# Forward pass of a two-layer hybrid network over 256 tokens

A Trainium2 kernel in Tile, and a series of changes to it. Each change is traced through the code, then its result is given.

Two token generators, one for each block of 128 rows, walk through feed-forward, convolution, attention and state-space stages, and `Sched` interleaves them with small spawned helpers. `Weights` streams weight units by DMA into raw tiles and makes slot tiles from them, in slots that are shared with the activations of the mixers, and `block` takes those units by an index in stored order. `mm3` multiplies high and low parts of inputs and weights on TensorE into PSUM banks; ScalarE and VectorE evacuate the banks, and GpSimd computes the `pow` behind each reciprocal root. Python lambdas over dictionaries such as `f["mdone"]` decide when an instruction is issued, and Tile derives the semaphores from the order in which instructions touch each tile. A read that is issued before its write, or a write issued before an older value has been read, is therefore carried out in that order.

## The inputs

The reference program's inputs, by name, type and shape:

~~~text
x: float32 [1, 256, 1024]
ffn_norm_pre: float32 [2, 2, 1024]
ffn_norm_post: float32 [2, 2, 1024]
ffn_w_gate_up: float32 [2, 2, 1024, 5632]
ffn_w_down: float32 [2, 2, 2816, 1024]
mix_norm_pre: float32 [2, 1024]
mix_norm_post: float32 [2, 1024]
conv_w_in: float32 [1, 1024, 2048]
conv_b_in: float32 [1, 2048]
conv_w_dw: float32 [1, 31, 1024]
conv_b_dw: float32 [1, 1024]
conv_ln_g: float32 [1, 1024]
conv_ln_b: float32 [1, 1024]
conv_w_out: float32 [1, 1024, 1024]
conv_b_out: float32 [1, 1024]
kv_norm: float32 [1024]
w_kv: float32 [1024, 2048]
attn_w_q: float32 [1, 1024, 1024]
attn_w_o: float32 [1, 1024, 1024]
even_mix_norm_2: float32 [1, 1024]
even_w_in_2: float32 [1, 1024, 4640]
na_q_norm_2: float32 [1, 64]
na_k_norm_2: float32 [1, 64]
na_rel_bias_2: float32 [1, 8, 15, 31]
ssd_conv_w_2: float32 [1, 4, 2048]
ssd_conv_b_2: float32 [1, 2048]
ssd_dt_bias_2: float32 [1, 2, 16]
ssd_A_log_2: float32 [1, 2, 16]
ssd_D_2: float32 [1, 16]
ssd_out_norm_2: float32 [1, 1024]
even_w_out_2: float32 [1, 1536, 1024]
odd_mix_norm_2: float32 [1, 1024]
odd_w_qkv_2: float32 [1, 1024, 1536]
gqa_q_norm_2: float32 [1, 64]
gqa_k_norm_2: float32 [1, 64]
odd_w_out_2: float32 [1, 1024, 1024]
ffn_norm_2: float32 [2, 1024]
ffn_w13_2: float32 [2, 1024, 5632]
ffn_w2_2: float32 [2, 2816, 1024]
~~~

## The kernel

This version passes the check below. Parts that the changes do not touch are left out, as marked.

~~~python
from collections import deque
from contextlib import ExitStack
import concourse.bass as bass
import concourse.tile as tile
from concourse import mybir
F32 = mybir.dt.float32
F32R = mybir.dt.float32r
AF = mybir.ActivationFunctionType
OP = mybir.AluOpType
AX = mybir.AxisListType.X
P = 128
D = 1024
NJ = 11
NEG = -1e30
RMS_EPS = 1e-6
LN_EPS = 1e-5
TAPS = 31
PE_TAPS = (14, 15, 15, 16)
SLOTS = 12
RAW = 3
LEAD = 5
LAG = 6
WARM = 8
COLS = {}
# ... lines 25 to 30 left out
NCOL = _n
ROWS = {n: i for i, n in enumerate(("post00", "mixp0", "post01", "post10", "mixp1", "post11",
                                    "bin0", "bin1", "bout", "dskip"))}
SMALL = {"dtb": (0, 32), "alog": (32, 32), "gqn": (64, 64), "gkn": (128, 64)}
CONST = {}
# ... lines 36 to 39 left out
NCONST = _n
class Model:
    GRAIN = 128
    def __init__(self):
        self.free = dict.fromkeys(("PE", "ACT", "DVE", "POOL", "DMA"), 0.0)
        self.keys = {}
        self.mem = {}
    def bind(self, ap, key):
        self.keys[ap.tensor.name] = key
# ... lines 49 to 60 left out
    def ready(self, aps, eng=None):
        t = 0.0
        for ap in aps:
            m, cs = self.cells(ap)
            for c in cs:
                w = m.get(c)
                if w:
                    t = max(t, w[0] + (0.13 if w[1] != eng else 0.0))
        return t
# ... lines 70 to 99 left out
def _size(ap):
    n = 1
    for s in ap.shape[1:]:
        n *= s
    return n
class Engine:
    def __init__(self, model, name, real):
        self.model, self.name, self.real = model, name, real
    def __getattr__(self, method):
        f = getattr(self.real, method)
        def call(*args, **kw):
            r = f(*args, **kw)
            isap = lambda v: hasattr(v, "tensor") and hasattr(v, "ap")
            outs = [args[0]] + [v for k, v in kw.items() if k == "accum_out" and isap(v)]
            ins = [v for v in args[1:] if isap(v)] + [v for k, v in kw.items() if k != "accum_out" and isap(v)]
            c = self.cost(method, args, kw, outs, ins)
            if method == "dma_start":
                self.model.op("DMA", outs, ins, c, 2.0)
            else:
                self.model.op(self.name, outs, ins, c)
            return r
# ... lines 121 to 144 left out
    def __init__(self, f):
        self.f = f
    def __call__(self):
        return self.f()
class Sched:
    def __init__(self, model, pump):
        self.m = model
        self.tasks = []
        self.pump = pump
        self.turn = 0
    def spawn(self, gen, prio=1):
        self.tasks.append([gen, prio, None, None, 0, False])
    def run(self):
# ... lines 158 to 186 left out
class Weights:
# ... lines 188 to 199 left out
    def add(self, ap, n):
        base = 2 * len(self.units)
        for i in range(n):
            self.units.append(ap[i])
        return base
    def loads(self, n=RAW):
        b = self.b
        while self.dma < len(self.units) and self.dma < self.split // 2 + n:
            r = b.tile(b.rawp, [P, 2048], f"raw{self.dma % RAW}")
# ... lines 209 to 216 left out
    def pump(self, force):
        b = self.b
        m = b.m
        while True:
# ... lines 221 to 230 left out
            t = b.tile(b.slots, [P, 2, 1024], name, F32R)
# ... lines 232 to 241 left out
    def ready(self, h):
        self.req = max(self.req, h + 1)
        return h < self.split
    def get(self, h, i):
        t = self.slot[h][1]
        return t[:, 0, i * 512:i * 512 + 512], t[:, 1, i * 512:i * 512 + 512]
    def done(self, h, n=1):
        self.left[h] -= n
        if self.left[h] == 0:
            self.give(self.slot.pop(h)[0])
    def give(self, name):
        if self.asked:
            self.asked -= 1
            self.taken.append(name)
        else:
            self.free.append(name)
    def ask(self, n):
        for _ in range(n):
            if self.free:
                self.taken.append(self.free.pop())
            else:
                self.asked += 1
    def have(self, n):
        return len(self.taken) >= n
    def take(self):
        return self.taken.popleft()
BUFS = {"w": (512, 10), "v": (256, 8), "x": (260, 2)}
class Body:
    def __init__(self, ctx, tc, a, out, stop=None):
        self.tc, self.nc, self.a, self.out, self.stop = tc, tc.nc, a, out, stop
        nc = tc.nc
        pool = lambda n, **k: ctx.enter_context(tc.tile_pool(name=n, bufs=1, **k))
# ... lines 274 to 297 left out
    def tile(self, pool, shape, tag, dt=F32):
        t = pool.tile(shape, dt, name=tag, tag=tag, bufs=1)
        self.m.bind(t, ("s", tag))
        return t
    def solo(self, shape, tag, dt=F32):
        return self.tile(self.one, shape, tag, dt)
    def need(self, *aps):
        return When(lambda: self.m.ready(aps))
    def later(self, eng, backlog):
        return When(lambda: self.m.free[eng] - backlog)
    def pick(self, kind, n, lock):
        names = [(kind, i) for i in range(n) if (kind, i) not in self.locked]
        assert names, kind
        fresh = [k for k in names if self.stamp.get(k, (-1, 0))[0] != self.S.turn]
        def key(k):
            cells = self.m.mem.get(k if kind == "b" else ("s", f"{k[0]}{k[1]}"), {})
            return max([max(c[0], c[2]) for c in cells.values()] or [0.0])
        k = min(fresh, key=key) if fresh else min(names, key=lambda k: self.stamp[k][1])
# ... lines 316 to 319 left out
        return k
    def room(self, kind, n=1):
        total, keep = (8, 2) if kind == "b" else (BUFS[kind][1], kind != "x")
        return total - sum(1 for k in self.locked if k[0] == kind) - keep >= n
    def buf(self, kind, shape, dt=F32, lock=False):
        k = self.pick(kind, BUFS[kind][1], lock)
        return self.tile(self.wk, shape, f"{k[0]}{k[1]}", dt)
    def hold(self, kind, shape, dt=F32):
        return self.buf(kind, shape, dt, True)
    def bank(self, shape=None, lock=False):
        k = self.pick("b", 8, lock)
        t = self.psum.tile(shape or [P, 512], F32, name=f"bank{k[1]}", tag=f"bank{k[1]}", bufs=1)
        self.m.bind(t, k)
        return t
    def drop(self, *tiles):
        for t in tiles:
            k = self.m.keys[t.tensor.name]
            self.locked.remove(k if k[0] == "b" else (k[1][0], int(k[1][1:])))
    def holdbank(self, shape=None):
        return self.bank(shape, True)
    def col(self, name, i=0):
        c = COLS[name] + i
        return self.cols[:, c:c + 1]
    def const(self, name, w=P):
        c = CONST[name]
        return self.consts[:, c:c + w]
# ... lines 346 to 377 left out
    def loadrow(self):
        if self.nrow < len(self.rowq):
            n = self.rowq[self.nrow]
            t = self.rowbuf[self.nrow % 2]
            self.dma.dma_start(t, self.a["rows"][ROWS[n]:ROWS[n] + 1].to_broadcast([P, D]))
            self.rows[n] = t
            self.rowleft[n] = 1 if n == "dskip" else 2
            self.nrow += 1
    def rowdone(self, n):
        self.rowleft[n] -= 1
        if self.rowleft[n] == 0:
            assert self.nrow < 2 or self.rowq.index(n) == self.nrow - 2
            self.loadrow()
    def transpose(self, out, in_):
        self.pe.transpose(out, in_, self.ident[:in_.shape[0], :in_.shape[0]])
    def mm3(self, ps, xh, xl, wh, wl, start, stop):
        mm = self.pe.matmul
        mm(ps, xh, wh, start=start, stop=False)
        mm(ps, xh, wl, start=False, stop=False)
        mm(ps, xl, wh, start=False, stop=stop)
    def rsqrt(self, dst, src):
        n = _size(src)
        self.pool.tensor_tensor(dst, src, self.mhalf[:, :n], op=OP.pow)
    def stat(self, shape, tag):
        n = self.stats[tag] = self.stats.get(tag, 0) + 1
        return self.tile(self.one, shape, f"{tag}_{n % 6}")
    def sumsq(self, src, ss, scale):
        j = self.solo([P, 512], "junk")
        self.act.activation(j[:, :_size(src)], src, AF.Square, scale=scale, accum_out=ss)
    def rstd2(self, ss, eps, tag):
        v = self.stat([P, 2], tag)
        self.dve.tensor_scalar(v[:, 0:1], ss[:, 0:1], ss[:, 1:2], eps, op0=OP.add, op1=OP.add)
        self.rsqrt(v[:, 1:2], v[:, 0:1])
        return v[:, 1:2]
    def block(self, t, h, tiles):
        W = self.W
        yield (lambda: (t or self.pos[0] - self.pos[1] < LAG) and W.ready(h),
               lambda: self.m.ready([W.slot[h][1]] + [v for x in tiles for v in x[1:3]]), "gemm")
        for i, (ps, xh, xl, s, e) in enumerate(tiles):
            wh, wl = W.get(h, i)
            self.mm3(ps, xh, xl, wh, wl, s, e)
        W.done(h)
        self.pos[t] = h + 1
    def chunk(self, t, h, ps, xh, xl, n=8):
        for q in range(n // 2):
            yield from self.block(t, h + q, [(ps, xh[:, t, k], xl[:, t, k], k == 0, k == n - 1)
                                             for k in (2 * q, 2 * q + 1)])
    def wout(self, t, h, acc, k0, nk, total, xh, xl):
        for k in range(nk):
            yield from self.block(t, h + k, [(acc[n], xh[:, t, k], xl[:, t, k], k0 + k == 0, k0 + k == total - 1)
                                             for n in range(2)])
    def banks(self, n, shape=None):
        yield lambda: self.room("b", n)
        return [self.holdbank(shape) for _ in range(n)]
    def hilo(self, t, tr, k0, gains):
        for g, hi, lo in gains:
            for i in range(4):
                self.act.activation(hi[:, t, k0 + i], tr[:, i], AF.Copy, scale=self.col(g, k0 + i))
        for g, hi, lo in gains:
            for i in range(4):
                self.dve.scalar_tensor_tensor(lo[:, t, k0 + i], tr[:, i], self.col(g, k0 + i), hi[:, t, k0 + i],
                                              op0=OP.mult, op1=OP.subtract)
    def split(self, src, hi, lo):
        self.act.activation(hi, src, AF.Copy)
        self.dve.tensor_sub(lo, src, hi)
    def xT(self, t, gains):
        self.phase[t] += 1
        for n in range(2):
            yield self.need(self.X[:, t, n * 512:n * 512 + 512])
            tr = self.bank([P, 4, P])
            for i in range(4):
                self.transpose(tr[:, i], self.X[:, t, (4 * n + i) * P:(4 * n + i + 1) * P])
            self.hilo(t, tr, 4 * n, gains)
    def prestats(self, t):
        ss = self.stat([P, 2], "ss")
        for n in range(2):
            self.sumsq(self.X[:, t, n * 512:n * 512 + 512], ss[:, n:n + 1], 1 / 32)
        return self.rstd2(ss, RMS_EPS, "pre")
# ... lines 456 to 484 left out
    def resid(self, t, acc):
        yield self.need(*acc)
        for n in range(2):
            x = self.X[:, t, n * 512:n * 512 + 512]
            self.dve.tensor_add(x, x, acc[n])
        self.drop(*acc)
    def ffn(self, t, base, rs):
        f, ht = self.f, self.hts[t]
        acc = None
        f["hn"][t] = 0
        def down(j):
            yield lambda: f["hn"][t] > j
            h = base + 6 * j + (8 if j < NJ - 1 else 4)
            for i in range(2):
                yield from self.block(t, h + i, [(acc[n], ht[j % 2][:, 0, i], ht[j % 2][:, 1, i],
                                                  j == 0 and i == 0, j == NJ - 1 and i == 1) for n in range(2)])
        for j in range(NJ):
            up, = yield from self.banks(1)
            yield from self.chunk(t, base + (0 if j == 0 else 6 * j - 2), up, self.xh, self.xl)
            yield lambda: self.room("v", 2)
            sg = self.buf("v", [P, 256])
            hh = self.hold("v", [P, 256])
            self.act.activation(sg, up[:, :256], AF.Silu, scale=rs)
            self.dve.scalar_tensor_tensor(hh, up[:, 256:], rs, sg, op0=OP.mult, op1=OP.mult)
            self.drop(up)
            self.S.spawn(self.put_h(t, j, hh), 0)
            if j == 1:
                acc = yield from self.banks(2)
            if j:
                yield from down(j - 1)
        yield from down(NJ - 1)
        return acc
    def put_h(self, t, j, hh):
        ht = self.hts[t]
        yield self.need(hh)
        tr = self.bank([P, 2, P])
        for i in range(2):
            self.transpose(tr[:, i], hh[:, i * P:(i + 1) * P])
        self.split(tr, ht[j % 2][:, 0], ht[j % 2][:, 1])
        self.drop(hh)
        self.f["hn"][t] += 1
    def slotset(self, t, key, n, make):
        f, W = self.f, self.W
        if t == 0:
            W.ask(n)
            yield lambda: W.have(n)
            f[key] = [W.take() for _ in range(n)]
            make(f[key])
        else:
            yield lambda: key in f
    def giveback(self, key):
        for s in self.f[key]:
            self.W.give(s)
    def conv(self, t, base, rs):
        f = self.f
        def make(sl):
            f["uT"] = [self.tile(self.slots, [P, 4, TAPS - 1 + 256], sl[i]) for i in range(2)]
# ... lines 542 to 544 left out
            f["bin"] = self.tile(self.slots, [P, 2, D], sl[2])
# ... lines 546 to 555 left out
            f["taps"] = set()
            self.S.spawn(self.diags(), 1)
            self.S.spawn(self.taps_dve(), 0)
            self.S.spawn(self.taps_pe(), 3)
        yield from self.slotset(t, "cslots", 6, make)
        f["cacc"][t] = yield from self.banks(2, [P, 4, P])
        for j in range(4):
# ... lines 563 to 572 left out
            self.dve.tensor_mul(u, ag[:, :256], sg)
            self.S.spawn(self.put_uT(t, j, u), 0)
        yield lambda: f["cdone"][t] == 8
        acc = f["cacc"][t]
# ... lines 577 to 587 left out
        yield self.need(mv)
        ln = [self.hold("w", [P, 512]) for _ in range(2)]
        for n in range(2):
            self.act.activation(ln[n], flat(acc[n]), AF.Identity, scale=mv[:, 2:3], bias=mv[:, 3:4])
        self.drop(*acc)
        for n in range(2):
            yield self.need(ln[n])
            tr = self.bank([P, 4, P])
            for i in range(4):
                self.transpose(tr[:, i], ln[n][:, i * P:(i + 1) * P])
            self.drop(ln[n])
            s = self.buf("w", [P, 4, P])
            for i in range(4):
                k = 4 * n + i
                self.act.activation(s[:, i], tr[:, i], AF.Silu, scale=self.col("lng", k), bias=self.col("lnb", k))
            hi = self.xh[:, t, 4 * n:4 * n + 4]
            self.dve.tensor_copy(hi, s)
            self.dve.tensor_sub(self.xl[:, t, 4 * n:4 * n + 4], s, hi)
        if t == 1:
            self.giveback("cslots")
        out = yield from self.banks(2)
        yield from self.wout(t, base + 16, out, 0, 8, 8, self.xh, self.xl)
        return out
    def put_uT(self, t, j, u):
        f = self.f
        yield self.need(u)
        tr = self.bank([P, 2, P])
        for i in range(2):
            self.transpose(tr[:, i], u[:, i * P:(i + 1) * P])
        self.drop(u)
        for i in range(2):
            c = 2 * j + i
            self.act.activation(f["uT"][c // 4][:, c % 4, TAPS - 1 + t * P:TAPS - 1 + t * P + P], tr[:, i], AF.Copy)
        f["un"][j] += 1
    def diags(self):
        f = self.f
        for c in range(8):
            if c >= 3:
                yield lambda: f["pe"][c - 3]
            n = PE_TAPS[c // 2]
            dg = self.tile(self.slots, [P, n, P], f["dslots"][c % 3])
            for k in range(n):
                if k % 3 == 0:
                    yield self.later("ACT", 0.5)
                self.act.activation(dg[:, k], self.ident, AF.Copy, scale=self.col("wdw", c * TAPS + k))
            f["diag"][c] = dg
    def taps_dve(self):
        f = self.f
        for j in range(4):
            yield lambda: f["un"][j] == 2 and self.room("v", 3)
            u = [f["uT"][(2 * j + i) // 4][:, (2 * j + i) % 4] for i in range(2)]
            yield self.need(*u)
            r = [self.hold("v", [P, 256]) for _ in range(2)]
            for k in range(PE_TAPS[j], TAPS):
                for i in range(2):
                    c = 2 * j + i
                    w = self.col("wdw", c * TAPS + k)
                    if k == PE_TAPS[j]:
                        self.dve.tensor_scalar(r[i], u[i][:, k:k + 256], w, self.col("bdw", c), op0=OP.mult, op1=OP.add)
                    else:
                        self.dve.scalar_tensor_tensor(r[i], u[i][:, k:k + 256], w, r[i], op0=OP.mult, op1=OP.add)
                if (k - PE_TAPS[j]) % 2:
                    yield self.later("DVE", 2.5)
            f["cr"][j] = r
            for t in range(2):
                self.S.spawn(self.combine(j, t), 0)
    def taps_pe(self):
        f = self.f
        def tap(t, c, k):
            u, dg = f["uT"][c // 4][:, c % 4], f["diag"][c][:, k]
            yield (None, self.need(u, dg), "gemm")
            self.pe.matmul(f["cacc"][t][c // 4][:, c % 4], u[:, t * P + k:t * P + k + P], dg,
                           start=c % 4 == 0 and k == 0, stop=False, skip_group_check=True)
        for j in range(4):
            yield lambda: f["un"][j] == 2 and 2 * j in f["diag"]
            if j < 3:
                order = [(t, c, k) for c in (2 * j, 2 * j + 1) for k in range(PE_TAPS[j]) for t in range(2)]
            else:
                order = [(t, c, k) for t in range(2) for c in (6, 7) for k in range(PE_TAPS[j])]
            for t, c, k in order:
                if c not in f["diag"]:
                    yield lambda: c in f["diag"]
                yield from tap(t, c, k)
                if k == PE_TAPS[j] - 1:
                    if t == 1:
                        f["pe"][c] = 1
                    if c % 2:
                        f["taps"].add((j, t))
    def combine(self, j, t):
        f = self.f
        r = f["cr"][j]
        yield (lambda: (j, t) in f["taps"], self.need(*r))
        for i in range(2):
            c = 2 * j + i
            f["cdone"][t] += 1
            self.pe.matmul(f["cacc"][t][c // 4][:, c % 4], r[i][:, t * P:(t + 1) * P], self.ident,
                           start=False, stop=f["cdone"][t] in (4, 8), skip_group_check=True)
        f["cl"][j] += 1
        if f["cl"][j] == 2:
            self.drop(*r)
    def moba(self, t, base, rs):
        f = self.f
        def make(sl):
            f["kT"] = self.tile(self.slots, [P, 2, 8, P], sl[0])
            f["qT"] = self.tile(self.slots, [P, 2, 8, P], sl[1])
            f["v"] = self.tile(self.slots, [P, 2, D], sl[2])
            f["mdone"] = {}
            f["mattn"] = [0, 0]
        yield from self.slotset(t, "mslots", 3, make)
        rq = self.stat([P, 1], "rq")
        self.dve.tensor_scalar_mul(rq, rs, 128 ** -0.5)
        for i, (kind, c) in enumerate((("q", 0), ("q", 1), ("k", 0), ("v", 0), ("k", 1), ("v", 1))):
            ps, = yield from self.banks(1)
            hi, lo = (self.xh, self.xl) if kind == "q" else (f["kvh"], f["kvl"])
            yield from self.chunk(t, base + 4 * i, ps, hi, lo)
            if kind == "v":
                self.act.activation(f["v"][:, t, c * 512:c * 512 + 512], ps, AF.Copy, scale=rs)
                f["mdone"]["v", t, c] = True
                self.S.spawn(self.moba_attn(t, c), 0)
            else:
                yield lambda: self.room("w", 1)
                tok = self.hold("w", [P, 512])
                self.act.activation(tok, ps, AF.Copy, scale=rq if kind == "q" else rs)
                self.S.spawn(self.put_T(t, tok, f[kind + "T"], c, (kind, t, c)), 0)
            self.drop(ps)
        yield lambda: f["mattn"][t] == 2
        if t == 1:
            self.giveback("mslots")
        out = yield from self.banks(2)
        yield from self.wout(t, base + 24, out, 0, 8, 8, self.xh, self.xl)
        return out
    def put_T(self, t, tok, dst, c, key):
        yield self.need(tok)
        tr = self.bank([P, 4, P])
        for i in range(4):
            self.transpose(tr[:, i], tok[:, i * P:(i + 1) * P])
        self.drop(tok)
        self.dve.tensor_copy(dst[:, t, 4 * c:4 * c + 4], tr)
        self.f["mdone"][key] = True
    def moba_attn(self, t, c):
        f = self.f
        nd = self.const("nd", 256)
        nk = t + 1
        hpg = 4 // nk
        v, kT, qT = f["v"], f["kT"], f["qT"]
        wants = [("q", t, c)] + [(n, i, c) for n in "kv" for i in range(nk)]
        yield (lambda: all(w in f["mdone"] for w in wants) and self.room("b", 1))
        oT = self.holdbank([P, 4, P])
        prob = {}
        def score(g):
            h0 = 4 * c + g * hpg
            ps = self.bank([P, hpg, nk, P])
            for i in range(hpg):
                self.pe.matmul(ps[:, i], qT[:, t, h0 + i], kT[:, 0:nk, h0 + i], start=True, stop=True)
            s = prob[g] = self.hold("w", [P, hpg, nk * P])
            for i in range(hpg):
                self.dve.scalar_tensor_tensor(s[:, i], nd[:, 256 - nk * P:256], 2.0 ** -(h0 + i + 1),
                                              ps[:, i].rearrange("p a b -> p (a b)"), op0=OP.mult, op1=OP.add)
            st = self.stat([P, 3, 4], "sm")
            self.dve.tensor_reduce(st[:, 0, :hpg], s, op=OP.max, axis=AX, negate=True)
            for i in range(hpg):
                self.act.activation(s[:, i], s[:, i], AF.Exp, bias=st[:, 0, i:i + 1], accum_out=st[:, 1, i:i + 1])
            self.dve.reciprocal(st[:, 2, :hpg], st[:, 1, :hpg])
            for i in range(hpg):
                self.dve.tensor_scalar_mul(s[:, i], s[:, i], st[:, 2, i:i + 1])
        yield (lambda: self.room("w", 3), self.need(qT[:, t, 4 * c:4 * c + 4], kT[:, t, 4 * c:4 * c + 4]))
        score(0)
        for g in range(nk):
            if g + 1 < nk:
                yield lambda: self.room("w", 2)
                score(g + 1)
            s = prob.pop(g)
            yield self.need(s)
            tr = self.bank([P, hpg, nk, P])
            for i in range(hpg):
                for k in range(nk):
                    self.transpose(tr[:, i, k], s[:, i, k * P:(k + 1) * P])
            self.drop(s)
            pt = self.hold("w", [P, hpg, nk, P])
            self.act.activation(pt, tr, AF.Copy)
            yield self.need(pt, v[:, 0:nk, 512 * c:512 * c + 512])
            for i in range(hpg):
                h = 4 * c + g * hpg + i
                for k in range(nk):
                    self.pe.matmul(oT[:, h % 4], v[:, k, h * P:(h + 1) * P], pt[:, i, k], start=(k == 0), stop=(k == nk - 1))
            self.drop(pt)
        self.split(oT, self.xh[:, t, 4 * c:4 * c + 4], self.xl[:, t, 4 * c:4 * c + 4])
        self.drop(oT)
        f["mattn"][t] += 1
    def headnorm(self, tok, nh):
        st = self.stat([P, 2, 8], "hn")
        self.headstats(tok, nh, st, 0.125, RMS_EPS)
        yield self.need(st)
        v = tok.rearrange("p (h d) -> p h d", h=nh)
        self.dve.tensor_mul(v, v, st[:, 1, :nh].unsqueeze(2).to_broadcast([P, nh, 64]))
    def na_qk(self, t, tok, dst, gain):
        yield (lambda: self.room("w", 1), self.need(tok))
        yield from self.headnorm(tok, 8)
        yield self.need(tok)
        tr = self.bank([P, 4, P])
        for i in range(4):
            self.transpose(tr[:, i], tok[:, i * P:(i + 1) * P])
        self.drop(tok)
        self.act.activation(dst[:, t], tr, AF.Copy, scale=self.col(gain))
        self.f["naqk"] += 1
    def even(self, t, base, rs):
        f, W = self.f, self.W
        def make(sl):
            qk = self.tile(self.slots, [P, 2, 2, 4, P], sl[0])
            f["naqT"], f["nakT"] = qk[:, 0], qk[:, 1]
            vo = self.tile(self.slots, [P, 2, 2, 512], sl[1])
            f["nav"], f["nao"] = vo[:, 0], vo[:, 1]
            f["naqk"] = f["nadone"] = f["naexp"] = f["qkv"] = f["zdone"] = f["xsn"] = 0
            f["ydone"] = set()
            f["ers"] = {}
            bias = [self.tile(self.slots, [P, 4, 6, 64], s) for s in sl[2:4]]
            for i in range(2):
                self.dma.dma_start(bias[i], self.a["nabias"][:, 4 * i:4 * i + 4])
            f["nab"] = bias
        yield from self.slotset(t, "es", 4, make)
        f["ers"][t] = rs
        for c in range(3):
            ps, = yield from self.banks(1)
            yield from self.chunk(t, base + 4 * c, ps, self.xh, self.xl)
            if c == 2:
                self.act.activation(f["nav"][:, t], ps, AF.Copy, scale=rs)
            else:
                yield lambda: self.room("w", 2)
                tok = self.hold("w", [P, 512])
                self.act.activation(tok, ps, AF.Copy, scale=rs)
                self.S.spawn(self.na_qk(t, tok, f["naqT" if c == 0 else "nakT"], "naq" if c == 0 else "nak"), 0)
            self.drop(ps)
        f["qkv"] += 1
        if t == 0:
            yield lambda: f["qkv"] == 2
            f["nao_bank"] = yield from self.banks(2)
            for i in range(2):
                self.S.spawn(self.na(i), 0)
            yield from self.xbc(base + 12)
            self.pos = [base + 28, base + 28]
            f["xbcdone"] = True
        else:
            yield lambda: "xbcdone" in f
        yield lambda: f["nadone"] == 2
        if "zs" not in f:
            f["zs"] = self.tile(self.slots, [P, 2, D], f["es"][1])
# ... lines 834 to 851 left out
    def na(self, t):
# ... lines 853 to 902 left out
        if "nah" not in f:
            nh = self.tile(self.slots, [P, 2, 2, 4, P], f["es"][0], F32R)
# ... lines 905 to 910 left out
    def xbc(self, h0):
# ... lines 912 to 919 left out
        bct = self.tile(self.slots, [P, 2, 4, 256], sl[0])
        f["BT"], f["CT"] = bct[:, 0], bct[:, 1]
        f["xf"] = self.tile(self.slots, [P, 8, 256], sl[1])
        f["xs"] = self.tile(self.slots, [P, 2, D], sl[2])
# ... lines 924 to 936 left out
        for k in range(8):
            for n, (i, x) in enumerate(((0, self.xh), (1, self.xh), (0, self.xl))):
                mm(ps, wh[:, i, k], x[:, :, k], start=(k == 0 and n == 0), stop=(k == 7 and n == 2))
        self.drop(wh)
        dr = self.hold("v", [32, 256])
        self.dve.tensor_copy(dr, ps)
        self.S.spawn(self.ssd(dr), 0)
        for c in range(4):
            bk = yield from self.banks(2, [P, 2, 256])
            for q in range(4):
# ... lines 947 to 957 left out
                W.done(h, 2)
            self.S.spawn(self.xconv(c, bk, rb), 0)
    def xconv(self, c, bk, rb):
        f = self.f
# ... lines 962 to 999 left out
    def ssd(self, dr):
# ... lines 1001 to 1009 left out
        V = self.hold("w", [P, 8, 2, 32])
        E = self.hold("w", [P, 512])
# ... lines 1012 to 1020 left out
        A = E[:, 384:416]
# ... lines 1022 to 1063 left out
        f["scb"] = [self.tile(self.slots, [P, 2, 6, P], s) for s in f["es"][2:4]]
# ... lines 1065 to 1092 left out
        items = [(2 * b + i, d, c) for b in range(2) for c in range(2) for i in range(2) for d in range(2)]
        self.S.spawn(self.seg(items), 0)
        self.S.spawn(self.segmul(items), 0)
        self.S.spawn(self.sprep(), 0)
        Y = None
        for n, (g, d, c) in enumerate(items):
            b = g // 2
            if n % 4 == 0:
                Y, = yield from self.banks(1, [P, 2, 4, 64])
# ... lines 1102 to 1123 left out
            if n % 4 == 3:
                self.S.spawn(self.ysum(b, c, Y), 0)
        self.drop(E, *mk, *f["sB"][0], *f["sB"][1])
    def seg(self, items):
        f = self.f
        ac = f["sac"]
        for n, (g, d, c) in enumerate(items):
            yield lambda: n - f["sused"] < 3 and self.room("w", 1)
            yield self.later("ACT", 0.3)
# ... lines 1133 to 1144 left out
    def segmul(self, items):
        f = self.f
        for n, (g, d, c) in enumerate(items):
            yield (lambda: n in f["segs"], lambda: self.m.ready([f["segs"][n]]))
            s = f["segs"].pop(n)
            self.dve.tensor_tensor(s, s, f["scb"][g // 2][:, g % 2, 2 * d + c].unsqueeze(1).to_broadcast([P, 4, P]), op=OP.mult)
            f["segm"][n] = s
    def sprep(self):
# ... lines 1153 to 1155 left out
        for b in range(2):
            for c in range(2):
                h = slice(8 * b, 8 * b + 8)
                q = slice(512 * b, 512 * b + 512)
                yield (lambda: f["xsn"] >= 4 * b + 4, self.need(f["xs"][:, :, q]))
                for k, (i, sc, d) in enumerate(((3, c, 0), (1, 1 - c, 1 - c), (3, c, 1))):
                    yield lambda: self.room("w", 1)
                    yield self.later("DVE", 2.5)
# ... lines 1164 to 1171 left out
    def ysum(self, b, c, bank):
        f = self.f
        yield self.need(bank)
        y = f["y"][:, b, c]
        self.dve.tensor_add(y, y, bank.rearrange("p a h d -> p (a h d)"))
        self.drop(bank)
        f["ydone"].add((b, c))
# ... lines 1179 to 1210 left out
    def rope_tables(self, rt):
        cos = self.const("cos", 64).rearrange("p (t d) -> p t d", t=2)
        sin = self.const("sin", 64).rearrange("p (t d) -> p t d", t=2)
        for k, n in enumerate(("gqn", "gkn")):
            g = self.srow[:, SMALL[n][0]:SMALL[n][0] + 64].rearrange("p (d two) -> p d two", two=2)
            tab = rt[:, k].rearrange("p (t i d) -> p t i d", t=2, i=4)
            for t in range(2):
                for i, (gi, w) in enumerate(((0, cos), (1, sin), (0, sin), (1, cos))):
                    self.dve.tensor_mul(tab[:, t, i], w[:, t], g[:, :, gi])
            self.f[n] = tab
    def headstats(self, tok, nh, st, scale, eps):
        sq = self.buf("w", [P, 512])
        self.act.activation(sq[:, :nh * 64], tok, AF.Square, scale=scale)
        self.dve.tensor_reduce(st[:, 0, :nh], sq[:, :nh * 64].rearrange("p (h d) -> p h d", h=nh), op=OP.add, axis=AX)
        self.dve.tensor_scalar_add(st[:, 0, :nh], st[:, 0, :nh], eps)
        self.rsqrt(st[:, 1, :nh], st[:, 0, :nh])
# ... lines 1227 to 1260 left out
    def odd(self, t, base, rs):
        f, W = self.f, self.W
        def make(sl):
            f["oqT"] = self.tile(self.slots, [P, 2, 8, P], sl[0])
            kv = self.tile(self.slots, [P, 2, D], sl[1])
            f["okT"] = kv[:, 0].rearrange("p (t h d) -> p t h d", t=2, h=4)
            f["ov"] = kv[:, 1, :512].rearrange("p (t d) -> p t d", t=2)
            f["oo"] = self.tile(self.slots, [P, 2, D], sl[2])
            f["oq"] = {}
            f["okn"] = 0
            f["on"] = [0, 0]
            self.rope_tables(kv[:, 1, 512:].rearrange("p (a b) -> p a b", a=2))
        yield from self.slotset(t, "os", 3, make)
        for c in range(3):
# ... lines 1275 to 1278 left out
            if c == 0:
                self.act.activation(tok[:, :256], ps[:, :256], AF.Copy, scale=rs)
                self.act.activation(f["ov"][:, t], ps[:, 256:], AF.Copy, scale=rs)
                self.S.spawn(self.odd_k(t, tok), 0)
            else:
                self.act.activation(tok, ps, AF.Copy, scale=rs)
                self.S.spawn(self.odd_q(t, tok, c - 1), 0)
                self.S.spawn(self.odd_attn(t, c - 1), (2 * t + c - 1) * 0.1)
            self.drop(ps)
        acc = None
# ... lines 1289 to 1301 left out
    def odd_attn(self, t, c):
# ... lines 1303 to 1306 left out
        for u in range(2):
# ... lines 1308 to 1327 left out
            for i in range(2):
# ... lines 1329 to 1337 left out
                for j in range(2):
                    h = 4 * u + i + 2 * j
                    kv = 2 * c + u
                    for k in range(2):
                        self.pe.matmul(o[:, h * 64:h * 64 + 64], pt[:, j, k], f["ov"][:, k, kv * 64:kv * 64 + 64],
                                       start=(k == 0), stop=(k == 1))
                self.drop(pt)
# ... lines 1345 to 1350 left out
    def token(self, t):
        f, B = self.f, self.base
        g = lambda n: [(n, self.xh, self.xl)]
        def fin(n):
            if self.stop == n:
                self.dma.dma_start(self.out[0, t * P:(t + 1) * P], self.X[:, t])
                return True
        yield from self.xT(t, g("pre00"))
        rs = self.prestats(t)
        for l in range(2):
# ... lines 1361 to 1369 left out
            else:
                def make(sl):
                    f["kvh"] = self.tile(self.slots, [P, 2, 8, P], sl[0], F32R)
                    f["kvl"] = self.tile(self.slots, [P, 2, 8, P], sl[1], F32R)
# ... lines 1374 to 1394 left out
            rs = self.prestats(t)
            acc = yield from (self.odd if l else self.even)(t, B[mix], rs)
            yield from self.resid(t, acc)
            if fin(mix):
                return
            yield from self.xT(t, g(f"ffn{l}"))
            rs = self.prestats(t)
            acc = yield from self.ffn(t, B[f"g{l}"], rs)
            yield from self.resid(t, acc)
            if l == 0 and fin("g0"):
                return
        for n in range(2):
            c = slice(n * 512, n * 512 + 512)
            self.dma.dma_start(self.out[0, t * P:(t + 1) * P, c], self.X[:, t, c])
    def run(self):
        a = self.a
        self.base = {}
        for n, w, c in (("f00", "wf0", 33), ("m0", "wconv", 12), ("f01", "wf1", 33), ("f10", "wf2", 33),
                        ("m1", "wattn", 16), ("f11", "wf3", 33), ("even", "weven", 24), ("g0", "wg0", 33),
                        ("odd", "wodd", 10), ("g1", "wg1", 33)):
            self.base[n] = self.W.add(a[w], c)
            if n == self.stop:
                break
        self.start()
        self.S.spawn(self.token(0), 1)
        self.S.spawn(self.token(1), lambda: 0.95 if self.phase[0] > self.phase[1] else 2)
        self.S.run()
def body(tc, a, out, stop=None):
    with ExitStack() as ctx:
        Body(ctx, tc, a, out, stop).run()
def _layout(i):
    import numpy as np
    f = lambda v: np.asarray(v)
    z = {k: f(v) for k, v in i.items()}
    o = {"x": z["x"].reshape(256, D)}
    def chunks(w, order=None):
        kk, n = w.shape
        c = w.reshape(kk // 512, 4, P, n // 512, 512).transpose(3, 0, 2, 1, 4)
        return c.reshape(-1, P, 2048)
    def kmajor(w):
        kk, n = w.shape
        c = w.reshape(kk // 256, 2, P, n // 512, 512).transpose(0, 2, 1, 3, 4)
        return c.reshape(-1, P, 2048)
    def pairs(w):
        kk, n = w.shape
        return w.reshape(kk, 2, n // 512, 256).transpose(0, 2, 1, 3).reshape(kk, n)
    def ffn(up, down):
        u = chunks(pairs(up)).reshape(NJ, 2, P, 2048)
        d = kmajor(down).reshape(NJ, 1, P, 2048)
        parts = [u[0]]
        for j in range(1, NJ):
            parts += [u[j], d[j - 1]]
        parts.append(d[NJ - 1])
        return np.concatenate(parts)
    for n, (l, s) in enumerate(((0, 0), (0, 1), (1, 0), (1, 1))):
        o[f"wf{n}"] = ffn(z["ffn_w_gate_up"][l, s], z["ffn_w_down"][l, s])
    o["wconv"] = np.concatenate([chunks(pairs(z["conv_w_in"][0])), kmajor(z["conv_w_out"][0])])
    kv = z["w_kv"]
    o["wattn"] = np.concatenate([chunks(u) for u in (z["attn_w_q"][0], kv[:, :512], kv[:, D:D + 512], kv[:, 512:D], kv[:, D + 512:])]
                                + [kmajor(z["attn_w_o"][0])])
    w = z["even_w_in_2"][0]
    q, k, v, zz, xs, bm, cm, dt = np.split(w, np.cumsum([512, 512, 512, 1024, 1024, 512, 512]), axis=1)
    o["weven"] = np.concatenate([chunks(u) for u in (q, k, v, bm, cm, xs, zz)] + [kmajor(z["even_w_out_2"][0])])
    o["wdt"] = dt.reshape(8, P, 32).transpose(1, 0, 2)
    w = z["odd_w_qkv_2"][0]
    o["wodd"] = np.concatenate([chunks(w[:, D:]), chunks(w[:, :D]), kmajor(z["odd_w_out_2"][0])])
    for l in range(2):
        o[f"wg{l}"] = ffn(z["ffn_w13_2"][l], z["ffn_w2_2"][l])
    pad = np.full((8, 15, 32), NEG, np.float32)
    pad[:, :, :31] = z["na_rel_bias_2"][0]
    qc, kc = np.arange(64)[:, None], np.arange(64)[None, :]
    lo = np.clip(qc - 8, 0, 48)
    dx = np.where((kc >= lo) & (kc < lo + 16), np.clip(kc - qc, -15, 15) + 15, 31)
    half = [pad[:, d:d + 6][:, :, dx].transpose(2, 0, 1, 3) for d in (5, 4)]
    o["nabias"] = np.concatenate(half)
    cols = np.zeros((P, NCOL), np.float32)
    def put(name, v):
        v = v.reshape(-1, P).T
        cols[:, COLS[name]:COLS[name] + v.shape[1]] = v
    for l in range(2):
        for s in range(2):
            put(f"pre{l}{s}", z["ffn_norm_pre"][l, s])
        put(f"mix{l}", z["mix_norm_pre"][l])
    put("kvn", z["kv_norm"])
    put("even", z["even_mix_norm_2"][0])
    put("odd", z["odd_mix_norm_2"][0])
    put("ffn0", z["ffn_norm_2"][0])
    put("ffn1", z["ffn_norm_2"][1])
    put("lng", z["conv_ln_g"][0])
    put("lnb", z["conv_ln_b"][0])
    put("bdw", z["conv_b_dw"][0])
    w = z["conv_w_dw"][0].reshape(TAPS, 8, P).transpose(2, 1, 0)
    cols[:, COLS["wdw"]:COLS["wdw"] + 8 * TAPS] = w.reshape(P, 8 * TAPS)
    w = z["ssd_conv_w_2"][0].reshape(4, 16, P).transpose(2, 1, 0)
    cols[:, COLS["cw"]:COLS["cw"] + 64] = w.reshape(P, 64)
    put("cb", z["ssd_conv_b_2"][0])
    put("onorm", z["ssd_out_norm_2"][0])
    put("naq", np.tile(z["na_q_norm_2"][0], 2))
    put("nak", np.tile(z["na_k_norm_2"][0], 2))
    o["cols"] = cols
    o["srow"] = np.concatenate([z["ssd_dt_bias_2"][0].ravel(), z["ssd_A_log_2"][0].ravel(), z["gqa_q_norm_2"][0],
                                z["gqa_k_norm_2"][0]])[None]
    rows = np.zeros((len(ROWS), D), np.float32)
    for l in range(2):
        for s in range(2):
            rows[ROWS[f"post{l}{s}"]] = z["ffn_norm_post"][l, s]
        rows[ROWS[f"mixp{l}"]] = z["mix_norm_post"][l]
    b = pairs(z["conv_b_in"].reshape(1, 2 * D)).reshape(2, D)
    rows[ROWS["bin0"]], rows[ROWS["bin1"]] = b[0], b[1]
    rows[ROWS["bout"]] = z["conv_b_out"][0]
    rows[ROWS["dskip"]] = np.repeat(z["ssd_D_2"][0], 64)
    o["rows"] = rows
    c = np.zeros((P, NCONST), np.float32)
    p = np.arange(P)
    c[:, CONST["ident"]:CONST["ident"] + P] = np.eye(P)
    dist = p[:, None] - p[None, :]
# ... lines 1511 to 1515 left out
    fr = (10000.0 ** (-np.arange(0, 32, 2, dtype=np.float32) / 32)).astype(np.float32)
    ang = np.concatenate([(tt // 64)[:, None].astype(np.float32) * fr, (tt % 64)[:, None].astype(np.float32) * fr], axis=1)
    for n, fn in (("cos", np.cos), ("sin", np.sin)):
        v = fn(ang.astype(np.float64)).astype(np.float32).reshape(2, P, 32).transpose(1, 0, 2).reshape(P, 64)
# ... lines 1520 to 1525 left out
def kernel(**inputs):
    import concourse.bacc as _bacc
    from concourse.bass_utils import run_bass_kernel_spmd as _run
    nc = _bacc.Bacc("TRN2", target_bir_lowering=False, num_devices=1)
    arrays = _layout(inputs)
    a = {n: nc.dram_tensor(n, v.shape, F32, kind="ExternalInput").ap() for n, v in arrays.items()}
    out = nc.dram_tensor("out_0_dram", (1, 256, D), F32, kind="ExternalOutput").ap()
    with tile.TileContext(nc) as tc:
        body(tc, a, out)
    r = _run(nc, [arrays], core_ids=[0])
    return r.results[0]["out_0_dram"]
~~~

## The check

Each version is built for the chip and then run in the instruction-level simulator with its race detector on. The run must end, and the outputs must be finite and agree with the reference within bounds. A version can fail by a data race (a PSUM bank conflict among them), a semaphore race, a deadlock, NaN or inf, wrong values, a read of memory that it has not written, or a refusal by the build. The simulator fills memory that was never written with NaN and refuses most reads of bytes that still belong to an earlier tile. Tile gives a tile its slot at its first write; tiles of one tag take their slots in the order in which the code first writes them, while other ready work may be reordered; a deadlock over slots is found when the kernel is built.

## Change 1, to the kernel above

~~~diff
--- before.py
+++ after.py
@@ -696,19 +696,20 @@
         yield from self.slotset(t, "mslots", 3, make)
         rq = self.stat([P, 1], "rq")
         self.dve.tensor_scalar_mul(rq, rs, 128 ** -0.5)
-        for i, (kind, c) in enumerate((("q", 0), ("q", 1), ("k", 0), ("v", 0), ("k", 1), ("v", 1))):
+        for i, (kind, c) in enumerate((("k", 0), ("q", 0), ("v", 0), ("k", 1), ("q", 1), ("v", 1))):
             ps, = yield from self.banks(1)
             hi, lo = (self.xh, self.xl) if kind == "q" else (f["kvh"], f["kvl"])
             yield from self.chunk(t, base + 4 * i, ps, hi, lo)
             if kind == "v":
                 self.act.activation(f["v"][:, t, c * 512:c * 512 + 512], ps, AF.Copy, scale=rs)
                 f["mdone"]["v", t, c] = True
-                self.S.spawn(self.moba_attn(t, c), 0)
             else:
                 yield lambda: self.room("w", 1)
                 tok = self.hold("w", [P, 512])
                 self.act.activation(tok, ps, AF.Copy, scale=rq if kind == "q" else rs)
                 self.S.spawn(self.put_T(t, tok, f[kind + "T"], c, (kind, t, c)), 0)
+                if kind == "q":
+                    self.S.spawn(self.moba_attn(t, c), 0)
             self.drop(ps)
         yield lambda: f["mattn"][t] == 2
         if t == 1:
@@ -730,7 +731,7 @@
         nk = t + 1
         hpg = 4 // nk
         v, kT, qT = f["v"], f["kT"], f["qT"]
-        wants = [("q", t, c)] + [(n, i, c) for n in "kv" for i in range(nk)]
+        wants = [("q", t, c)] + [("k", i, c) for i in range(nk)]
         yield (lambda: all(w in f["mdone"] for w in wants) and self.room("b", 1))
         oT = self.holdbank([P, 4, P])
         prob = {}
@@ -765,6 +766,7 @@
             self.drop(s)
             pt = self.hold("w", [P, hpg, nk, P])
             self.act.activation(pt, tr, AF.Copy)
+            yield lambda: all(("v", i, c) in f["mdone"] for i in range(nk))
             yield self.need(pt, v[:, 0:nk, 512 * c:512 * c + 512])
             for i in range(hpg):
                 h = 4 * c + g * hpg + i
@@ -1449,8 +1451,8 @@
     for n, (l, s) in enumerate(((0, 0), (0, 1), (1, 0), (1, 1))):
         o[f"wf{n}"] = ffn(z["ffn_w_gate_up"][l, s], z["ffn_w_down"][l, s])
     o["wconv"] = np.concatenate([chunks(pairs(z["conv_w_in"][0])), kmajor(z["conv_w_out"][0])])
-    kv = z["w_kv"]
-    o["wattn"] = np.concatenate([chunks(u) for u in (z["attn_w_q"][0], kv[:, :512], kv[:, D:D + 512], kv[:, 512:D], kv[:, D + 512:])]
+    kv, wq = z["w_kv"], z["attn_w_q"][0]
+    o["wattn"] = np.concatenate([chunks(u) for u in (kv[:, :512], wq[:, :512], kv[:, D:D + 512], kv[:, 512:D], wq[:, 512:], kv[:, D + 512:])]
                                 + [kmajor(z["attn_w_o"][0])])
     w = z["even_w_in_2"][0]
     q, k, v, zz, xs, bm, cm, dt = np.split(w, np.cumsum([512, 512, 512, 1024, 1024, 512, 512]), axis=1)
~~~

The change interleaves the projections in `moba` as k, q, v per half, reorders `wattn` to match, spawns `moba_attn` after each q and moves its wait for v to before the output matmuls. Two things are to be checked: whether each v half is written before `moba_attn` reads it, and whether every q chunk has read `self.xh` and `self.xl` before `split` overwrites them.

In `moba` the v branch issues the activation into `f["v"]` and then sets `f["mdone"]["v", t, c] = True`. In `moba_attn` the line `yield lambda: all(("v", i, c) in f["mdone"] for i in range(nk))` stands before the matmuls into `oT`. Every v half is therefore written in issue order before it is read, and Tile turns that order into a dependency.

The chunk for `("q", 1)` reads `self.xh[:, t, k]` and `self.xl[:, t, k]` for k = 0 to 7. The loop now issues it after v of half 0 and after `("k", 1)`, which is 4 blocks or 24 matmuls. `moba_attn(t, 0)` starts after q of half 0; its scores need only q and k of that half, and no line in it names `("q", t, 1)`. For t = 0 only four matmuls stand between the v wait and `self.split(oT,`.

That `split` rewrites k = 0 to 3 of both tiles while the k projection is still ahead of q. The first two q blocks then multiply attention output. Nothing races, but heads 4 to 7 get wrong queries.

Verdict: it gives wrong values.

Result: the version gave wrong values.

~~~text
output 0 (1, 256, 1024): relative error 8.935e-01 (under 2e-2 is asked for); farthest at (0, 241, 209): 91.73020935058594 for -33.11532211303711
~~~

## Change 2, to the kernel above

~~~diff
--- before.py
+++ after.py
@@ -709,6 +709,8 @@
                 tok = self.hold("w", [P, 512])
                 self.act.activation(tok, ps, AF.Copy, scale=rq if kind == "q" else rs)
                 self.S.spawn(self.put_T(t, tok, f[kind + "T"], c, (kind, t, c)), 0)
+                if kind == "q":
+                    self.S.spawn(self.moba_attn(t, c), 0)
             self.drop(ps)
         yield lambda: f["mattn"][t] == 2
         if t == 1:
@@ -730,7 +732,7 @@
         nk = t + 1
         hpg = 4 // nk
         v, kT, qT = f["v"], f["kT"], f["qT"]
-        wants = [("q", t, c)] + [(n, i, c) for n in "kv" for i in range(nk)]
+        wants = [("q", t, c)] + [("k", i, c) for i in range(nk)]
         yield (lambda: all(w in f["mdone"] for w in wants) and self.room("b", 1))
         oT = self.holdbank([P, 4, P])
         prob = {}
@@ -765,12 +767,14 @@
             self.drop(s)
             pt = self.hold("w", [P, hpg, nk, P])
             self.act.activation(pt, tr, AF.Copy)
+            yield lambda: all(("v", i, c) in f["mdone"] for i in range(nk))
             yield self.need(pt, v[:, 0:nk, 512 * c:512 * c + 512])
             for i in range(hpg):
                 h = 4 * c + g * hpg + i
                 for k in range(nk):
                     self.pe.matmul(oT[:, h % 4], v[:, k, h * P:(h + 1) * P], pt[:, i, k], start=(k == 0), stop=(k == nk - 1))
             self.drop(pt)
+        yield (lambda: ("q", t, 1) in f["mdone"], self.need(oT))
         self.split(oT, self.xh[:, t, 4 * c:4 * c + 4], self.xl[:, t, 4 * c:4 * c + 4])
         self.drop(oT)
         f["mattn"][t] += 1
@@ -1449,8 +1453,8 @@
     for n, (l, s) in enumerate(((0, 0), (0, 1), (1, 0), (1, 1))):
         o[f"wf{n}"] = ffn(z["ffn_w_gate_up"][l, s], z["ffn_w_down"][l, s])
     o["wconv"] = np.concatenate([chunks(pairs(z["conv_w_in"][0])), kmajor(z["conv_w_out"][0])])
-    kv = z["w_kv"]
-    o["wattn"] = np.concatenate([chunks(u) for u in (z["attn_w_q"][0], kv[:, :512], kv[:, D:D + 512], kv[:, 512:D], kv[:, D + 512:])]
+    kv, wq = z["w_kv"], z["attn_w_q"][0]
+    o["wattn"] = np.concatenate([chunks(u) for u in (kv[:, :512], wq[:, :512], kv[:, D:D + 512], kv[:, 512:D], wq[:, 512:], kv[:, D + 512:])]
                                 + [kmajor(z["attn_w_o"][0])])
     w = z["even_w_in_2"][0]
     q, k, v, zz, xs, bm, cm, dt = np.split(w, np.cumsum([512, 512, 512, 1024, 1024, 512, 512]), axis=1)
~~~

The change reorders the blocks of `wattn`, adds a spawn of `moba_attn` after each q projection, and moves its wait for v later, with a wait for `("q", t, 1)` before `split`. Two things are to be checked: whether the loop in `moba` takes weights in the order `wattn` stores them, and whether `moba_attn` runs exactly once per `(t, c)`.

The loop in `moba` still runs `(("q", 0), ("q", 1), ("k", 0), ("v", 0), ("k", 1), ("v", 1))`, and pass i takes the four blocks from `base + 4 * i`. `wattn` now stores `kv[:, :512]`, `wq[:, :512]`, `kv[:, D:D + 512]`, `kv[:, 512:D]`, `wq[:, 512:]`, `kv[:, D + 512:]`, and each of these fills four blocks. Pass 0 therefore builds q of half 0 from the k weights, and pass 1 builds q of half 1 from the q weights of half 0. Passes 2, 3 and 4 build k from v weights, v from k weights and k from q weights. Only pass 5 matches. All shapes agree, so nothing stops the build.

`moba_attn(t, c)` is spawned after each q and again by the retained line after each v. Four runs per token raise `f["mattn"][t]`, while `moba` waits for `== 2`, so the count no longer stands for both halves. That is a second fault. The mismatched weights come first: they enter at pass 0, before any `moba_attn` exists, and the attention output is wrong however the runs are counted.

Verdict: it gives wrong values.

Result: the version gave wrong values.

~~~text
output 0 (1, 256, 1024): relative error 1.106e+00 (under 2e-2 is asked for); farthest at (0, 186, 792): 73.6268310546875 for -85.76449584960938
~~~

## Change 3, to the kernel above

~~~diff
--- before.py
+++ after.py
@@ -703,12 +703,13 @@
             if kind == "v":
                 self.act.activation(f["v"][:, t, c * 512:c * 512 + 512], ps, AF.Copy, scale=rs)
                 f["mdone"]["v", t, c] = True
-                self.S.spawn(self.moba_attn(t, c), 0)
             else:
                 yield lambda: self.room("w", 1)
                 tok = self.hold("w", [P, 512])
                 self.act.activation(tok, ps, AF.Copy, scale=rq if kind == "q" else rs)
                 self.S.spawn(self.put_T(t, tok, f[kind + "T"], c, (kind, t, c)), 0)
+                if kind == "q":
+                    self.S.spawn(self.moba_attn(t, c), 0)
             self.drop(ps)
         yield lambda: f["mattn"][t] == 2
         if t == 1:
@@ -730,7 +731,7 @@
         nk = t + 1
         hpg = 4 // nk
         v, kT, qT = f["v"], f["kT"], f["qT"]
-        wants = [("q", t, c)] + [(n, i, c) for n in "kv" for i in range(nk)]
+        wants = [("q", t, c)] + [("k", i, c) for i in range(nk)]
         yield (lambda: all(w in f["mdone"] for w in wants) and self.room("b", 1))
         oT = self.holdbank([P, 4, P])
         prob = {}
@@ -765,12 +766,14 @@
             self.drop(s)
             pt = self.hold("w", [P, hpg, nk, P])
             self.act.activation(pt, tr, AF.Copy)
+            yield lambda: all(("v", i, c) in f["mdone"] for i in range(nk))
             yield self.need(pt, v[:, 0:nk, 512 * c:512 * c + 512])
             for i in range(hpg):
                 h = 4 * c + g * hpg + i
                 for k in range(nk):
                     self.pe.matmul(oT[:, h % 4], v[:, k, h * P:(h + 1) * P], pt[:, i, k], start=(k == 0), stop=(k == nk - 1))
             self.drop(pt)
+        yield (lambda: ("q", t, 1) in f["mdone"], self.need(oT))
         self.split(oT, self.xh[:, t, 4 * c:4 * c + 4], self.xl[:, t, 4 * c:4 * c + 4])
         self.drop(oT)
         f["mattn"][t] += 1
@@ -1449,8 +1452,8 @@
     for n, (l, s) in enumerate(((0, 0), (0, 1), (1, 0), (1, 1))):
         o[f"wf{n}"] = ffn(z["ffn_w_gate_up"][l, s], z["ffn_w_down"][l, s])
     o["wconv"] = np.concatenate([chunks(pairs(z["conv_w_in"][0])), kmajor(z["conv_w_out"][0])])
-    kv = z["w_kv"]
-    o["wattn"] = np.concatenate([chunks(u) for u in (z["attn_w_q"][0], kv[:, :512], kv[:, D:D + 512], kv[:, 512:D], kv[:, D + 512:])]
+    kv, wq = z["w_kv"], z["attn_w_q"][0]
+    o["wattn"] = np.concatenate([chunks(u) for u in (kv[:, :512], wq[:, :512], kv[:, D:D + 512], kv[:, 512:D], wq[:, 512:], kv[:, D + 512:])]
                                 + [kmajor(z["attn_w_o"][0])])
     w = z["even_w_in_2"][0]
     q, k, v, zz, xs, bm, cm, dt = np.split(w, np.cumsum([512, 512, 512, 1024, 1024, 512, 512]), axis=1)
~~~

The change reorders the blocks of `wattn`, spawns `moba_attn` after the q projection instead of v, and has it wait for v before the output matmuls and for `("q", t, 1)` before `split`. Two things are to be checked: whether `split` overwrites `self.xh` and `self.xl` only after both q chunks read them, and whether the loop in `moba` matches the block order of `wattn`.

The loop in `moba` issues the chunks for `("q", 0)` and `("q", 1)` as its first two passes, and these are the ones that read `self.xh` and `self.xl`. `put_T` for q of half 1 is spawned after its chunk, and its last line sets `self.f["mdone"][key] = True`. `moba_attn` waits with `yield (lambda: ("q", t, 1) in f["mdone"], self.need(oT))` directly before `split`. Both q chunks are therefore issued before the overwrite, and this place holds.

Pass i of that loop takes four blocks from `base + 4 * i`, and its order is q0, q1, k0, v0, k1, v1. `wattn` now concatenates `kv[:, :512]`, `wq[:, :512]`, `kv[:, D:D + 512]`, `kv[:, 512:D]`, `wq[:, 512:]`, `kv[:, D + 512:]`, which is k0, q0, v0, k1, q1, v1, four blocks each.

Pass 0 multiplies the q input by k0 weights, pass 1 by q0 weights. Pass 2 makes k0 from v0 weights, pass 3 makes v0 from k1 weights, and pass 4 makes k1 from q1 weights. Five of six projections use foreign weights of the same shape, so the kernel builds and computes wrong attention.

Verdict: it gives wrong values.

Result: the version gave wrong values.

~~~text
output 0 (1, 256, 1024): relative error 1.106e+00 (under 2e-2 is asked for); farthest at (0, 186, 792): 73.6268310546875 for -85.7631607055664
~~~

## Change 4, to the kernel above

~~~diff
--- before.py
+++ after.py
@@ -696,19 +696,20 @@
         yield from self.slotset(t, "mslots", 3, make)
         rq = self.stat([P, 1], "rq")
         self.dve.tensor_scalar_mul(rq, rs, 128 ** -0.5)
-        for i, (kind, c) in enumerate((("q", 0), ("q", 1), ("k", 0), ("v", 0), ("k", 1), ("v", 1))):
+        for i, (kind, c) in enumerate((("k", 0), ("q", 0), ("v", 0), ("k", 1), ("q", 1), ("v", 1))):
             ps, = yield from self.banks(1)
             hi, lo = (self.xh, self.xl) if kind == "q" else (f["kvh"], f["kvl"])
             yield from self.chunk(t, base + 4 * i, ps, hi, lo)
             if kind == "v":
                 self.act.activation(f["v"][:, t, c * 512:c * 512 + 512], ps, AF.Copy, scale=rs)
                 f["mdone"]["v", t, c] = True
-                self.S.spawn(self.moba_attn(t, c), 0)
             else:
                 yield lambda: self.room("w", 1)
                 tok = self.hold("w", [P, 512])
                 self.act.activation(tok, ps, AF.Copy, scale=rq if kind == "q" else rs)
                 self.S.spawn(self.put_T(t, tok, f[kind + "T"], c, (kind, t, c)), 0)
+                if kind == "q":
+                    self.S.spawn(self.moba_attn(t, c), 0)
             self.drop(ps)
         yield lambda: f["mattn"][t] == 2
         if t == 1:
@@ -730,7 +731,7 @@
         nk = t + 1
         hpg = 4 // nk
         v, kT, qT = f["v"], f["kT"], f["qT"]
-        wants = [("q", t, c)] + [(n, i, c) for n in "kv" for i in range(nk)]
+        wants = [("q", t, c)] + [("k", i, c) for i in range(nk)]
         yield (lambda: all(w in f["mdone"] for w in wants) and self.room("b", 1))
         oT = self.holdbank([P, 4, P])
         prob = {}
@@ -1449,8 +1450,8 @@
     for n, (l, s) in enumerate(((0, 0), (0, 1), (1, 0), (1, 1))):
         o[f"wf{n}"] = ffn(z["ffn_w_gate_up"][l, s], z["ffn_w_down"][l, s])
     o["wconv"] = np.concatenate([chunks(pairs(z["conv_w_in"][0])), kmajor(z["conv_w_out"][0])])
-    kv = z["w_kv"]
-    o["wattn"] = np.concatenate([chunks(u) for u in (z["attn_w_q"][0], kv[:, :512], kv[:, D:D + 512], kv[:, 512:D], kv[:, D + 512:])]
+    kv, wq = z["w_kv"], z["attn_w_q"][0]
+    o["wattn"] = np.concatenate([chunks(u) for u in (kv[:, :512], wq[:, :512], kv[:, D:D + 512], kv[:, 512:D], wq[:, 512:], kv[:, D + 512:])]
                                 + [kmajor(z["attn_w_o"][0])])
     w = z["even_w_in_2"][0]
     q, k, v, zz, xs, bm, cm, dt = np.split(w, np.cumsum([512, 512, 512, 1024, 1024, 512, 512]), axis=1)
~~~

The change interleaves the projections in `moba` as k, q, v per half, reorders `wattn` to match, spawns `moba_attn` after each q and removes v from `wants`. Two things are to be checked: whether `f["v"]` is written before the matmuls into `oT` read it, and whether both q chunks have read `self.xh` and `self.xl` before `split` overwrites them.

`f["v"]` is a fresh tile on a slot that weight tiles of `pump` also use, and its only printed writer is the v activation in `moba`. `moba_attn(t, c)` is now spawned after q, and `wants` names just q and k. Its remaining guard is `yield self.need(pt, v[:, 0:nk, 512 * c:512 * c + 512])`. `need` calls `Model.ready`, which takes the latest time among writes already recorded for those cells; `bind(t, ("s", tag))` keys them by slot, so at most an earlier tile's write is found there, and a v write that has not been issued adds no delay.

Once `put_T` has marked q and k, the scores, transposes and matmuls into `oT` can be issued while the token is still in the 4 blocks, 24 matmuls, of the v chunk. Tile then has no v write to order the matmul after, and it reads bytes that still belong to the slot's earlier tile.

`split` is a second fault: no line makes it wait for `("q", t, 1)`, whose chunk still reads all eight columns of `self.xh` and `self.xl`. In `moba_attn` the matmuls precede `split`, so the unwritten read is met first.

Verdict: it reads memory that it has not written, or goes out of bounds.

Result: the version read memory that it had not written, or went out of bounds.

~~~text
RuntimeError: Attempt to read data for sbuf tensor s9_5490 (id: 636) accessed memory that's potentially conflicting with
  - s9_5254 (line 299, 
~~~

## Change 5, to the kernel above

~~~diff
--- before.py
+++ after.py
@@ -642,7 +642,7 @@
                 for i in range(2):
                     c = 2 * j + i
                     w = self.col("wdw", c * TAPS + k)
-                    if k == PE_TAPS[j]:
+                    if k == PE_TAPS:
                         self.dve.tensor_scalar(r[i], u[i][:, k:k + 256], w, self.col("bdw", c), op0=OP.mult, op1=OP.add)
                     else:
                         self.dve.scalar_tensor_tensor(r[i], u[i][:, k:k + 256], w, r[i], op0=OP.mult, op1=OP.add)
~~~

The change makes the branch in `taps_dve` that selects `tensor_scalar` compare `k` with the whole of `PE_TAPS` instead of `PE_TAPS[j]`. Two things are to be checked: whether each `r[i]` is written before `scalar_tensor_tensor` reads it as the running sum, and whether the bias column `bdw` is added exactly once per channel block.

`PE_TAPS` is the tuple `(14, 15, 15, 16)`, and k is an integer from `range(PE_TAPS[j], TAPS)`. The test `k == PE_TAPS` compares an integer with a tuple and is false at every step. All taps of this loop therefore go to `scalar_tensor_tensor(r[i], u[i][:, k:k + 256], w, r[i], op0=OP.mult, op1=OP.add)`, which reads `r[i]` as its second tensor.

`r` comes from `self.hold("v", [P, 256])`, a new tile on one of the eight v buffers that earlier code has used. For j = 0 the first step is k = 14, i = 0. Nothing has written `r[0]` by then, since `tensor_scalar` was its initialising write. This instruction reads bytes of an earlier tile before its own first write lands, and on a chip the leftover would enter the sum.

The column `self.col("bdw", c)` is an operand of that skipped `tensor_scalar` alone in `taps_dve`. It is added zero times for each of the eight channel blocks, a second fault. It would only show in the values, after the unwritten read has already happened.

Verdict: it reads memory that it has not written, or goes out of bounds.

Result: the version read memory that it had not written, or went out of bounds.

~~~text
RuntimeError: Attempt to read data for sbuf tensor v2_1798 (id: 227) accessed memory that's potentially conflicting with
  - v2_1462 (line 299, 
~~~
